# A change to a kernel

A Trainium2 kernel in raw Bass. Each change is traced through the code before it is run; then its result is given, and at the end why.

## The inputs

From the reference program:

~~~python
D_MODEL = 2048
BATCH = 1
SEQ = 256
DEPTH = 1
HEAD_DIM = 128
N_MIX_HEADS = D_MODEL // HEAD_DIM
NSA_HEADS = N_MIX_HEADS // 2
NSA_KV_GROUPS = 2
NSA_HPG = NSA_HEADS // NSA_KV_GROUPS
NSA_CMP_STRIDE = 16
NSA_CMP_LEN = 2 * NSA_CMP_STRIDE
NSA_SEL_BLOCK = 64
NSA_TOPN = 16
NSA_WINDOW = 512
NSA_FORCE_BONUS = 1.0e4
MOBA_HEADS = N_MIX_HEADS - NSA_HEADS
MOBA_BLOCK = 256
MOBA_TOPK = 3
Q_BLK = 64
MEM_LEN = 256
XA_HEADS = 4
XA_DIM = 128
PEER_HEADS = 8
PEER_NKEYS = 128
PEER_NEXPERTS = PEER_NKEYS * PEER_NKEYS
PEER_QDIM = 256
PEER_TOPK = 16
PEER_TOK_BLK = 128
DN_ALPHA = (2 * DEPTH) ** 0.25
DN_BETA = (8 * DEPTH) ** -0.25
LN_EPS = 1e-5
NSA_Q_COLS = NSA_HEADS * HEAD_DIM
NSA_KV_COLS = NSA_KV_GROUPS * HEAD_DIM
NSA_GATE_COLS = NSA_HEADS * 3
MOBA_COLS = MOBA_HEADS * HEAD_DIM
IN_SPLITS = [NSA_Q_COLS] + [NSA_KV_COLS] * 6 + [NSA_GATE_COLS] + [MOBA_COLS] * 3
IN_COLS = sum(IN_SPLITS)
kernel_name = 'nsa_moba_peer_deepnorm_hybrid'
def setup_inputs(seed: int = 0) -> dict:
    key = jax.random.key(seed)
    ks = jax.random.split(key, 24)
    nrm = lambda k, shape, s: jax.random.normal(k, shape, jnp.float32) * s
    L = DEPTH
    return {
        'x': nrm(ks[0], (BATCH, SEQ, D_MODEL), 1.0),
        'mem': nrm(ks[1], (BATCH, MEM_LEN, D_MODEL), 1.0),
        'w_in': nrm(ks[2], (L, D_MODEL, IN_COLS), D_MODEL ** -0.5),
        'cmp_pe_k': nrm(ks[3], (L, NSA_CMP_LEN, HEAD_DIM), 0.1),
        'cmp_w1_k': nrm(ks[4], (L, NSA_CMP_LEN, HEAD_DIM, HEAD_DIM), (NSA_CMP_LEN * HEAD_DIM) ** -0.5),
        'cmp_w2_k': nrm(ks[5], (L, HEAD_DIM, HEAD_DIM), HEAD_DIM ** -0.5),
        'cmp_pe_v': nrm(ks[6], (L, NSA_CMP_LEN, HEAD_DIM), 0.1),
        'cmp_w1_v': nrm(ks[7], (L, NSA_CMP_LEN, HEAD_DIM, HEAD_DIM), (NSA_CMP_LEN * HEAD_DIM) ** -0.5),
        'cmp_w2_v': nrm(ks[8], (L, HEAD_DIM, HEAD_DIM), HEAD_DIM ** -0.5),
        'w_out': nrm(ks[9], (L, NSA_Q_COLS + MOBA_COLS, D_MODEL), DN_BETA * (NSA_Q_COLS + MOBA_COLS) ** -0.5),
        'ln1_g': 1.0 + nrm(ks[10], (L, D_MODEL), 0.01),
        'ln1_b': nrm(ks[11], (L, D_MODEL), 0.01),
        'xa_wq': nrm(ks[12], (L, D_MODEL, XA_HEADS * XA_DIM), D_MODEL ** -0.5),
        'xa_wkv': nrm(ks[13], (L, D_MODEL, 2 * XA_HEADS * XA_DIM), D_MODEL ** -0.5),
        'xa_wo': nrm(ks[14], (L, XA_HEADS * XA_DIM, D_MODEL), DN_BETA * (XA_HEADS * XA_DIM) ** -0.5),
        'ln2_g': 1.0 + nrm(ks[15], (L, D_MODEL), 0.01),
        'ln2_b': nrm(ks[16], (L, D_MODEL), 0.01),
        'peer_wq': nrm(ks[17], (L, D_MODEL, PEER_HEADS * PEER_QDIM), D_MODEL ** -0.5),
        'peer_subkeys': nrm(ks[18], (L, PEER_HEADS, 2, PEER_NKEYS, PEER_QDIM // 2), (PEER_QDIM // 2) ** -0.5),
        'peer_u': nrm(ks[19], (L, PEER_NEXPERTS, D_MODEL), D_MODEL ** -0.5),
        'peer_v': nrm(ks[20], (L, PEER_NEXPERTS, D_MODEL), DN_BETA),
        'ln3_g': 1.0 + nrm(ks[21], (L, D_MODEL), 0.01),
        'ln3_b': nrm(ks[22], (L, D_MODEL), 0.01),
    }
def setup_inputs(seed=0):
    import zlib
    import numpy as np
    out = dict(_drawn_inputs(seed))
    spreads = {}
    factors = {'cmp_pe_k': 7.832, 'ln3_g': 5.529, 'ln3_b': 5.651}
    for name, (base, spread) in spreads.items():
        noise = np.random.default_rng([zlib.crc32(name.encode()), seed]).standard_normal(out[name].shape)
        drawn = base * np.exp(spread * noise) if base else spread * noise
        out[name] = __import__('jax').numpy.asarray(drawn.astype(out[name].dtype))
    for name, factor in factors.items():
        out[name] = (out[name] * factor).astype(out[name].dtype)
    return out
~~~

## The kernel

This version passes the check below. Parts that the changes do not touch are left out, as marked.

~~~python
from contextlib import ExitStack
import concourse.bass as bass
from concourse import mybir
F32 = mybir.dt.float32
F32R = mybir.dt.float32r
U32 = mybir.dt.uint32
ALU = mybir.AluOpType
ACT = mybir.ActivationFunctionType
AX_X = mybir.AxisListType.X
P = 128
T = 256
TT = T // P
D = 2048
KO = D // P
NQ = D // 512
# ... lines 16 to 19 left out
XA_H = 4
# ... lines 21 to 37 left out
S_PQ = 77
# ... lines 39 to 47 left out
R = 4
# ... lines 49 to 55 left out
ND = 192
# ... lines 57 to 60 left out
N_NQ, N_GATE, N_MQK, N_XK, N_XQ, N_PQ, N_U = 8, 16, 17, 33, 37, 41, 57
# ... lines 62 to 66 left out
A_XO = A_H1 + XA_H
# ... lines 68 to 93 left out
def build(nc, a):
    with ExitStack() as ctx:
# ... lines 96 to 99 left out
        bank = [ctx.enter_context(nc.psum_tensor(f"bank{i}", [P, 512], F32)) for i in range(8)]
        with ExitStack() as c0:
            ring_raw = sb("ring_raw", [P, R, 2048], c=c0)
            ring_hi = sb("ring_hi", [P, R, 2048], F32R, c0)
            ring_lo = sb("ring_lo", [P, R, 2048], F32R, c0)
            act_split = sb("act_split", [P, KO, 2, T], F32R, c0)
# ... lines 106 to 115 left out
        ident = sb("ident", [P, P])
# ... lines 117 to 131 left out
        hres = sb("hres", [P, TT, D])
# ... lines 133 to 160 left out
        with ExitStack() as c1:
            gb = sb("gb", [P, 2, D], c=c1)
            mem_raw = sb("mem_raw", [P, KO, T], c=c1)
            xk = sb("xk", [P, XA_H, T], c=c1)
            with ExitStack() as c2:
                pq_first = sb("pq_first", [P, 2, 2048], F32R, c2)
# ... lines 167 to 182 left out
        h2T = sb("h2T", [P, KO, ND])
# ... lines 184 to 212 left out
        actT_hi, actT_lo = act_split[:, :, 0, :], act_split[:, :, 1, :]
# ... lines 214 to 243 left out
        landed = [sem(f"landed{r}") for r in range(R)]
# ... lines 245 to 247 left out
        hi_ready = sem("hi_ready")
        lo_ready = sem("lo_ready")
        slots_done = sem("slots_done")
# ... lines 251 to 260 left out
        dve_nb = sem("dve_nb")
# ... lines 262 to 267 left out
        act_hi = sem("act_hi")
        act_lo = sem("act_lo")
# ... lines 270 to 300 left out
        ln_ready = sem("ln_ready")
        ht_done = sem("ht_done")
# ... lines 303 to 341 left out
        h2_ready = sem("h2_ready")
# ... lines 343 to 355 left out
        def _(sp):
            for q in range(4):
                k, c = slice(4 * q, 4 * q + 4), slice(512 * q, 512 * q + 512)
                sp.dma_start(act_raw[:, k, :], a["xT"][:, k, :]).then_inc(x_landed[q], 16)
                for r in range(2):
                    sp.dma_start(ring_raw[:, r, c], a["stream"][r][:, c]).then_inc(first_landed[r][q], 16)
            for s in range(2, R):
                sp.dma_start(ring_raw[:, s, :], a["stream"][s]).then_inc(landed[s], 16)
            for s in range(R, S_U0):
                sp.wait_ge(lo_ready, s - R + 1)
                sp.dma_start(ring_raw[:, s % R, :], a["stream"][s]).then_inc(landed[s % R], 16)
# ... lines 367 to 371 left out
            sp.wait_ge(lo_ready, S_U0)
            for x in range(RP):
                if x == R:
                    sp.wait_ge(slots_done, S_U0)
# ... lines 376 to 394 left out
            for n, t in enumerate((1, 0)):
                for j in range(NQ):
                    sp.wait_ge(ln_ready, 16 + NQ * n + j + 1)
                    cols = slice(j * 512, (j + 1) * 512)
                    sp.dma_start(a["out"].rearrange("(t p) d -> p t d", p=P)[:, t, cols], hres[:, t, cols]).then_inc(stored, 16)
            sp.wait_ge(stored, 16 * TT * NQ)
        @block.gpsimd
        def _(pool):
            st = Steps(pool, pool_step)
            st.done(pool.memset(ident[:], 0.0))
# ... lines 405 to 410 left out
            st.done(pool.affine_select(out=ident[:], in_=ident[:], compare_op=ALU.not_equal, fill=1.0, base=0,
# ... lines 412 to 422 left out
            pool.wait_ge(act_lo, A_X)
            pool.dma_start(pe_raw[:], a["peT"]).then_inc(const_landed, 16)
            pool.dma_start(w2[:], a["w2"]).then_inc(const_landed, 16)
            for u in range(UNITS):
                pool.wait_ge(r_ready, u + 1)
                for t, (c0, c1) in enumerate(((0, P), (P, 384))):
                    pool.tensor_scalar(z[:, u % DEEP, c0:c1], z[:, u % DEEP, c0:c1], rr[:, u % DEEP, t:t + 1], None,
                                       ALU.mult).then_inc(p_ready, 1)
            pool.wait_ge(act_lo, A_MIX)
            pool.dma_start(hres[:], a["x"]).then_inc(res_landed, 16)
            pool.dma_start(mem_raw[:], a["memT"]).then_inc(mem_landed, 16)
            for k in range(2):
                if k:
# ... lines 436 to 441 stand in the diff
            pool.iota(iota_row[:], [[1, P]], base=0, channel_multiplier=0, allow_small_or_imprecise_dtypes=True).then_inc(consts, 1)
            pool.wait_ge(slots_done, S_U0)
            for half in range(2):
                pool.dma_start(hrow[half * NS:(half + 1) * NS, :], hres[NS:P, 1, :]).then_inc(hrow_landed, 16)
            pool.wait_ge(eix_ready, 1)
            for half in range(2):
                pool.dma_start(eidx[half * NS:(half + 1) * NS, :],
                               eix[NS:P, half * GATHERS:(half + 1) * GATHERS]).then_inc(eidx_landed, 16)
            pool.wait_ge(eidx_landed, 32)
            for n in range(2 * GATHERS):
                if n >= BUFS:
# ... lines 453 to 466 left out
        def _(pe):
            PASSES = ((0, 0), (0, 1), (1, 0))
            ring = (ring_hi, ring_lo)
            act = (actT_hi, actT_lo)
            def block_slot(s, n, lap=None, fresh=None, tiles=(0, KO)):
                if tiles[0] == 0 and s > 1:
                    pe.wait_ge(lo_ready, s + 1 if lap is None else lap + (s + 1))
                for k in range(*tiles):
                    if fresh and k % 4 == 0:
                        pe.wait_ge(act_lo, fresh[k // 4])
                    if s < 2 and k % 4 == 0:
                        if k < 12:
                            pe.wait_ge(first_lo, k // 2 + s + 1)
                        else:
                            pe.wait_ge(lo_ready, s + 1)
                    hi, lo = (pq_first[:, w] if s == S_PQ else ring[w][:, s % R] for w in range(2))
                    pe.matmul(bank[n % 2][:, :], hi[:, k * P:(k + 1) * P], act_split[:, k].rearrange("p c t -> p (c t)"),
                              start=(k == 0), stop=False, skip_group_check=True)
                    last = pe.matmul(bank[n % 2][:, 0:T], lo[:, k * P:(k + 1) * P], actT_hi[:, k, :], start=False,
                                     stop=(k == KO - 1), skip_group_check=True)
                if tiles[1] == KO:
                    last.then_inc(slots_done, 1)
            def row_slot(s, q, nq, outs, fresh=None):
                r = s % R
                pe.wait_ge(lo_ready, s + 1)
                if fresh:
                    pe.wait_ge(act_lo, fresh)
                for t in range(TT):
                    for j in range(4):
                        k = 4 * q + j
                        for n, (x, w) in enumerate(PASSES):
                            last = pe.matmul(outs[t][:, :], act[x][:, k, t * P:(t + 1) * P],
                                             ring[w][:, r, j * 512:(j + 1) * 512],
                                             start=(q == 0 and j == 0 and n == 0),
                                             stop=(q == nq - 1 and j == 3 and n == 2))
                last.then_inc(slots_done, 1)
            def pair(m):
                return bank[2 + 2 * (m % 2)], bank[3 + 2 * (m % 2)]
            for q in range(4):
                for n in range(2):
                    block_slot(S_KC + n, n, fresh=(1, 2, 3, 4) if n == 0 else None, tiles=(4 * q, 4 * q + 4))
            for n in range(2, 8):
                pe.wait_ge(tb_out, n - 1)
                block_slot(S_KC + n, n)
# ... lines 511 to 525 left out
            for b in range(NSA_H):
                pe.wait_ge(tb_out, N_NQ + b - 1)
                block_slot(S_NQ + b, N_NQ + b)
# ... lines 529 to 535 left out
            block_slot(S_GATE, N_GATE)
# ... lines 537 to 541 left out
            for t in range(TT):
                last = pe.transpose(bank[7][:, t * P:(t + 1) * P], gateT[:, t * P:(t + 1) * P], ident[:])
# ... lines 544 to 574 left out
            def turn(u):
# ... lines 576 to 578 left out
                for i in range(3):
                    last = pe.transpose(bank[6 + u % 2][:, i * P:(i + 1) * P], z[:, u % DEEP, i * P:(i + 1) * P], ident[:])
                last.then_inc(pt_done, 1)
            def weigh(u):
# ... lines 583 to 589 left out
                if kind == 0:
                    pe.matmul(out[:, 0:T], vcm[:, h, :], pcT[:], start=True, stop=False, skip_group_check=True)
                pe.wait_ge(pt_out, u + 1)
                pe.matmul(out[:, 0:T], vN[:, 0, vcol:vcol + P], pT[:, u % 2, 0:T], start=(kind == 2), stop=False,
                          skip_group_check=True)
                pe.matmul(out[:, P:T], vN[:, 1, vcol:vcol + P], pT[:, u % 2, T:384], start=False, stop=True,
                          skip_group_check=True).then_inc(pv_done, 1)
            done = 0
            def moba_blocks(upto):
                nonlocal done
                while done < min(upto, 2 * MOBA_H):
                    pe.wait_ge(tb_out, N_MQK + done - 1)
                    block_slot(S_MQK + done, N_MQK + done)
# ... lines 603 to 623 left out
            for j in range(NQ):
                if j >= 2:
                    pe.wait_ge(dve_nb, 2 * (j - 1))
                for q in range(4):
                    row_slot(S_WOUT + 4 * j + q, q, 4, pair(3 + j), fresh=A_X + HEAD_QUARTERS.index(q) + 1 if j == 0 else None)
            for b in range(XA_H):
                pe.wait_ge(tb_out, N_XK + b - 1)
                block_slot(S_XK + b, N_XK + b, fresh=[A_MIX + 1 + q for q in range(4)] if b == 0 else None)
            pe.wait_ge(dve_nb, 6)
            def turn_residual(kq, banks, ready):
                pe.wait_ge(ln_ready, ready)
                for t in range(TT):
                    for i in range(4):
                        k = 4 * kq + i
                        last = pe.transpose(bank[banks[t]][:, i * P:(i + 1) * P], hres[:, t, k * P:(k + 1) * P], ident[:])
                    last.then_inc(ht_done, 1)
            for q in range(4):
                row_slot(S_XV + q, q, 4, pair(7))
                if q == 0:
                    pe.wait_ge(dve_nb, 8)
                if q >= 2:
                    pe.wait_ge(act_lo, A_MEM + 2 * (q - 1))
                turn_residual(q, HT_BANKS[q % 2], 2 * (q + 1))
            def turn_weights(h):
# ... lines 648 to 650 left out
                for kb in range(2):
                    for t in range(TT):
                        c = kb * T + t * P
                        last = pe.transpose(bank[6 + h % 2][:, c:c + P], xp[:, h, t * T + kb * P:t * T + kb * P + P], ident[:])
# ... lines 655 to 661 left out
            for b in range(XA_H):
                pe.wait_ge(tb_out, N_XQ + b - 1)
                block_slot(S_XQ + b, N_XQ + b, fresh=[A_MEM + 2 * (q + 1) for q in range(4)] if b == 0 else None)
# ... lines 665 to 670 left out
            for h in range(XA_H):
# ... lines 672 to 674 left out
                if h >= 2:
                    pe.wait_ge(act_lo, A_H1 + h - 1)
                for kb in range(2):
                    last = pe.matmul(bank[h % 2][:, 0:T], xv[:, kb, h * HD:(h + 1) * HD], xpT[:, h % 2, kb * T:(kb + 1) * T],
                                     start=(kb == 0), stop=(kb == 1))
                last.then_inc(xo_done, 1)
            pe.wait_ge(act_lo, A_XO)
            for t in range(TT):
                for j in range(NQ):
                    r = (S_XO + j) % R
                    if t == 0:
                        pe.wait_ge(lo_ready, S_XO + j + 1)
                    for i in range(4):
                        for n, (x, w) in enumerate(PASSES):
                            last = pe.matmul(bank[XO_BANKS[t][j]][:, :], act[x][:, i, t * P:(t + 1) * P],
# ... lines 690 to 705 stand in the diff
            for t in range(TT):
                for b in range(16):
                    last = pe.matmul(bank[4 * t + b // 4][:, (b % 4) * P:(b % 4 + 1) * P], pq[:, b, t * P:(t + 1) * P],
                                     subk[:, b, :], start=True, stop=True)
                last.then_inc(key_psum, 1)
            pe.wait_ge(key_out, 4)
            pe.wait_ge(h2_ready, 8)
            def early_slot(k, tiles=(0, KO)):
                if tiles[0] == 0:
                    pe.wait_ge(tb_out, N_U + k - 1)
                    pe.wait_ge(x_part[k % RP], 16 * (k // RP + 1))
                for ko in range(*tiles):
                    last = pe.matmul(bank[(N_U + k) % 2][:, 0:ND], experts[:, k % RP, ko * P:(ko + 1) * P], h2T[:, ko, :],
                                     start=(ko == 0), stop=(ko == KO - 1))
                if tiles[1] == KO:
# ... lines 721 to 723 left out
            for t in range(TT):
                pe.wait_ge(pick_ready, t + 1)
                for c in range(3):
                    last = pe.transpose(bank[2 + t][:, c * P:(c + 1) * P], pick[:, t, c].rearrange("p h k -> p (h k)"), ident[:])
# ... lines 728 to 741 left out
            def split_products(c, hi, lo, whole, j, first, final, fresh=False):
                rest = bank[C_BANK + j]
                pe.matmul(whole[:, :], w_split[:, c, 0:P], hi, start=first, stop=False, skip_group_check=True)
                pe.matmul(whole[:, :], w_split[:, c, ND:ND + P], hi, start=False, stop=False, skip_group_check=True)
                pe.matmul(rest[:, :], w_split[:, c, ND + P:ND + 2 * P], hi, start=fresh, stop=False, skip_group_check=True)
                pe.matmul(whole[:, :], w_split[:, c, 0:P], lo, start=False, stop=final, skip_group_check=True)
                return pe.matmul(rest[0:ND - P, :], w_split[:, c, P:ND], lo, start=False, stop=final, skip_group_check=True)
            def rest_products(c, hi, lo, j):
                rest = bank[C_BANK + j]
                pe.matmul(rest[:, :], w_split[:, c, ND + P:ND + 2 * P], hi, start=False, stop=False, skip_group_check=True)
                return pe.matmul(rest[0:ND - P, :], w_split[:, c, P:ND], lo, start=False, stop=(c == 7), skip_group_check=True)
            def whole_products(c, hi, lo, whole, first, final):
                pe.matmul(whole[:, :], w_split[:, c, 0:P], hi, start=first, stop=False, skip_group_check=True)
                pe.matmul(whole[:, :], w_split[:, c, ND:ND + P], hi, start=False, stop=False, skip_group_check=True)
                return pe.matmul(whole[:, :], w_split[:, c, 0:P], lo, start=False, stop=final, skip_group_check=True)
            pe.wait_ge(idx_out, 2)
            for c in range(N_EARLY):
                pe.wait_ge(w_ready, c + 1)
                pe.wait_ge(split_lo, c + 1)
                hi, lo = split(c)
                final = c == N_EARLY - 1
                for j in V0_LAST if final else V0_FIRST:
# ... lines 764 to 767 left out
                    cols = slice(j * 512, (j + 1) * 512)
                    last = split_products(c % 8, hi[:, cols], lo[:, cols], bank[V0_BANKS[j]], j, c == 0, final, c == 0)
# ... lines 770 to 772 left out
            def folded(j):
                pe.wait_ge(c_out, j + 1)
                if j >= 2:
                    pe.wait_ge(dve_nb, 16 + j - 1)
                cols = slice(j * 512, (j + 1) * 512)
# ... lines 778 to 784 left out
            for g in range(EARLY_G, GROUPS_P):
                for i in range(8):
# ... lines 787 to 793 left out
                    if i < U_SPLIT:
# ... lines 795 to 798 left out
                        hi, lo = split(m)
                        for ko in range(KO):
                            w = slice(ko * P, (ko + 1) * P)
                            pe.matmul(b[:, 0:2 * ND], hi[:, w], h2_split[:, ko].rearrange("p c t -> p (c t)"), start=(ko == 0),
                                      stop=False, skip_group_check=True)
                            last = pe.matmul(b[:, 0:ND], lo[:, w], h2_split[:, ko, 0, :], start=False, stop=(ko == KO - 1),
                                             skip_group_check=True)
                        last.then_inc(split_used, 1)
                    else:
                        tile, landing, count = raw_slot(2 * N_EARLY + PER_G * (g - EARLY_G) + i)
                        pe.wait_ge(landing, 16 * count)
                        for ko in range(KO):
                            last = pe.matmul(b[:, 0:ND], tile[:, ko * P:(ko + 1) * P], h2T[:, ko, :], start=(ko == 0),
                                             stop=(ko == KO - 1))
                        last.then_inc(u_done, 1)
                for j in range(NQ):
                    pe.wait_ge(v_out, 4 + max(0, NQ * (g - EARLY_G) + j - 1))
                    if g == GROUPS_P - 1 and j == NQ - 1:
                        break
                    for half in range(2):
                        m = split_v(g, 2 * j + half)
                        pe.wait_ge(split_lo, m + 1)
                        hi, lo = split(m)
# ... lines 822 to 847 left out
        def _(act):
            st = Steps(act, act_step)
            def high(s, lap=None):
                r, laps = s % R, 16 * (s // R + 1)
                act.wait_ge(landed[r], laps if lap is None else lap * (16 // R) + laps)
                if s == S_PQ:
                    act.copy(pq_first[:, 0], ring_raw[:, r, :]).then_inc(hi_ready, 1)
                    return
                if lap is not None:
                    act.wait_ge(slots_done, lap + (s - AHEAD))
                elif s >= R:
                    act.wait_ge(slots_done, s - AHEAD)
                act.copy(ring_hi[:, r, :], ring_raw[:, r, :]).then_inc(hi_ready, 1)
# ... lines 861 to 863 left out
            def rows_out(s, m, dst):
                act.wait_ge(slots_done, s + 1)
                for t in range(TT):
                    act.copy(dst(t), bank[2 + 2 * (m % 2) + t][:, :]).then_inc(act_nb, 1)
            def block_cross(s, n, scale=None):
                act.wait_ge(slots_done, s + 1)
# ... lines 870 to 876 left out
            for k in range(4):
                q = slice(4 * k, 4 * k + 4)
                act.wait_ge(x_landed[k], 16)
                act.copy(actT_hi[:, q, :], act_raw[:, q, :]).then_inc(act_hi, 1)
                c = slice(512 * k, 512 * k + 512)
                for r in range(2):
                    act.wait_ge(first_landed[r][k], 16)
                    act.copy(ring_hi[:, r, c], ring_raw[:, r, c]).then_inc(first_hi if k < 3 else hi_ready, 1)
            for s in range(2, AHEAD):
                high(s)
            for n in range(8):
                high(n + AHEAD)
                if n == 0:
                    act.wait_ge(act_lo, A_X)
# ... lines 891 to 894 left out
            def quarters_out(kv):
                act.wait_ge(quarter_psum, kv + 1)
                act.copy(quarters[:, kv, :], bank[6 + kv][:, 0:P]).then_inc(quarter_ready, 1)
# ... lines 898 to 904 left out
            act.copy(kcT[:], bank[6][:, 128:160]).then_inc(kc_ready, 1)
# ... lines 906 to 922 left out
            for b in range(2):
                act.wait_ge(vc_psum, b + 1)
                act.copy(vcm[:, 4 * b:4 * b + 4, :].rearrange("p h d -> p (h d)"), bank[4 + b][:, :]).then_inc(vc_ready, 1)
            act.wait_ge(pct_psum, 1)
            act.copy(pcT[:], bank[7][:, 0:T]).then_inc(pct_ready, 1)
# ... lines 928 to 933 left out
            def turned_out(u):
# ... lines 935 to 937 left out
                act.copy(pT[:, u % 2, :], bank[6 + u % 2][:, 0:384]).then_inc(pt_out, 1)
            def out_of_bank(u):
                h, i, kind = units[u][2], u // 3, u % 3
                if kind:
                    act.wait_ge(pv_done, u + 1)
                    act.copy(heads[:, h, :], bank[3 if kind == 2 else 2][:, 0:T]).then_inc(head_out, 1)
# ... lines 944 to 952 left out
            for u in range(UNITS + 2):
# ... lines 954 to 961 left out
                if u == UNITS - 2:
                    act.wait_ge(slots_done, S_WOUT)
                    for k in HEAD_QUARTERS[:2]:
                        q = slice(4 * k, 4 * k + 4)
                        act.wait_ge(head_out, 8)
                        act.copy(actT_hi[:, q, :], heads[:, q, :]).then_inc(act_hi, 1)
            for k in HEAD_QUARTERS[2:]:
                q = slice(4 * k, 4 * k + 4)
                act.wait_ge(head_out, 16)
                act.copy(actT_hi[:, q, :], heads[:, q, :]).then_inc(act_hi, 1)
            for s in range(S_WOUT, S_XK):
                high(s + AHEAD)
                if s >= S_XK - 4:
                    k = s - (S_XK - 4)
                    q = slice(4 * k, 4 * k + 4)
                    act.wait_ge(mem_landed, 16)
                    act.wait_ge(slots_done, s + 1)
                    act.copy(actT_hi[:, q, :], mem_raw[:, q, :]).then_inc(act_hi, 1)
# ... lines 980 to 985 left out
            def residual_high(kq, first):
                for t in range(TT):
                    act.wait_ge(ht_done, first + 2 * kq + t + 1)
                    act.copy(actT_hi[:, 4 * kq:4 * kq + 4, t * P:(t + 1) * P],
                             bank[HT_BANKS[kq % 2][t]][:].rearrange("p (k t) -> p k t", k=4)).then_inc(act_hi, 1)
            for q in range(4):
                high(S_XV + q + AHEAD)
                act.wait_ge(slots_done, S_XV + q + 1)
# ... lines 994 to 1005 left out
            def weights_out(h):
# ... lines 1007 to 1009 left out
                act.copy(xpT[:, h % 2, :], bank[6 + h % 2][:, :]).then_inc(xt_out, 1)
            cross_exp(2)
            weights_out(0)
            cross_exp(3)
            for h in range(1, XA_H + 1):
                if h < XA_H:
                    weights_out(h)
                if h:
                    act.wait_ge(xo_done, h)
                    act.copy(actT_hi[:, h - 1, :], bank[(h - 1) % 2][:, 0:T]).then_inc(act_hi, 1)
            high(S_XO + 3)
            high(S_PQ)
# ... lines 1022 to 1041 stand in the diff
                block_cross(S_PQ + b, N_PQ + b)
            act.wait_ge(key_psum, 1)
            for i in range(4):
                act.copy(sc[:, 4 * i:4 * i + 4, :].rearrange("p b k -> p (b k)"), bank[i][:, :]).then_inc(key_out, 1)
            def early_activation(k):
                act.wait_ge(u_done, k + 1)
                act.activation(early_chunk(k), bank[(N_U + k) % 2][:, 0:ND], ACT.Gelu_apprx_tanh).then_inc(tb_out, 1)
            for k in range(CHOICE_S):
                early_activation(k)
                if k == CHOICE_S - 4:
                    for t in (1, 0):
                        act.wait_ge(tv_ready, TT - t)
                        act.activation(pick[:, t, 2], tv[:, t], ACT.Exp).then_inc(te_done, 1)
                if k == CHOICE_S - 2:
                    for t in range(TT):
                        act.wait_ge(idx_psum, t + 1)
                        act.copy(idxT[:, :, t * P:(t + 1) * P],
                                 bank[2 + t][:, 0:384].rearrange("p (c t) -> p c t", c=3)).then_inc(idx_out, 1)
            for n in range(QUADS):
# ... lines 1061 to 1065 left out
                act.copy(stage[:, b, :, q4 * QUAD:(q4 + 1) * QUAD],
# ... lines 1067 to 1076 left out
            def split_high(m):
# ... lines 1078 to 1083 left out
                act.copy(split(m)[0], tile).then_inc(split_hi, 1)
            def w_high(c):
# ... lines 1086 to 1088 left out
                act.copy(w_split[:, c % 8, 2 * ND:2 * ND + NS], wt[:, c % 2, P:ND])
                act.copy(w_split[:, c % 8, 0:ND], wt[:, c % 2, :]).then_inc(w_hi, 1)
# ... lines 1091 to 1105 left out
            for m in range(N_EARLY):
                if m + 2 < N_EARLY:
                    w_high(m + 2)
                if m == H2_AT:
                    act.wait_ge(wt_ready, 4 * 8)
                    for n in range(2):
                        k = slice(8 * n, 8 * n + 8)
                        act.copy(h2_split[:, k, 0, :], h2T[:, k, :]).then_inc(h2_hi, 1)
                split_high(m + RH)
            for g in range(EARLY_G, GROUPS_P):
                for i in range(8):
# ... lines 1117 to 1119 left out
                    act.copy(ga[:, i % 2, :], bank[(N_U + i) % 2][:, ND:2 * ND]).then_inc(cross_out, 1)
# ... lines 1121 to 1126 left out
                for i in range(8):
# ... lines 1128 to 1132 left out
                    if g == GROUPS_P - 1 and i % 2:
# ... lines 1134 to 1137 left out
                        act.copy(accC[:, i // 2 * 512:(i // 2 + 1) * 512], bank[C_BANK + i // 2][:, :]).then_inc(c_out, 1)
            deviation(4, slice(1, 2))
            deviation(5, slice(0, 1))
        @block.vector
        def _(dve):
            st = Steps(dve, dve_step)
            def low(s, lap=None):
                r = s % R
                dve.wait_ge(hi_ready, s + 1 if lap is None else lap + (s + 1))
                if s == S_PQ:
                    part((pq_first[:, 0], pq_first[:, 1]), ring_raw[:, r, :]).then_inc(lo_ready, 1)
                    return
                dve.tensor_tensor(ring_lo[:, r, :], ring_raw[:, r, :], ring_hi[:, r, :].bitcast(F32),
                                  ALU.subtract).then_inc(lo_ready, 1)
# ... lines 1152 to 1155 left out
            def part(ap, src):
                return dve.tensor_tensor(ap[1], src, ap[0].bitcast(F32), ALU.subtract)
            for k in range(4):
                q = slice(4 * k, 4 * k + 4)
                dve.wait_ge(act_hi, k + 1)
                part((actT_hi[:, q, :], actT_lo[:, q, :]), act_raw[:, q, :]).then_inc(act_lo, 1)
                c = slice(512 * k, 512 * k + 512)
                for r in range(2):
                    if k < 3:
                        dve.wait_ge(first_hi, 2 * k + r + 1)
                    else:
                        dve.wait_ge(hi_ready, r + 1)
                    part((ring_hi[:, r, c], ring_lo[:, r, c]), ring_raw[:, r, c]).then_inc(first_lo if k < 3 else lo_ready, 1)
            for s in range(2, AHEAD):
                low(s)
            dve.wait_ge(act_lo, A_X)
            st.done(dve.memset(cmpT[:, :, T:], 0.0))
            dve.wait_ge(consts, 1)
            dve.tensor_reduce(join[:], ident[:].rearrange("p (j n) -> p n j", j=4), AX_X, ALU.add).then_inc(join_ready, 1)
# ... lines 1175 to 1225 left out
            dve.tensor_tensor(thn(zc), thn(zc), wide(mc), ALU.subtract).then_inc(zc_ready, 1)
# ... lines 1227 to 1284 left out
            def add_rows(s, bank0, j, scale, nb, stat):
                for t in range(TT):
                    h = hres[:, t, j * 512:(j + 1) * 512]
                    dve.scalar_tensor_tensor(out=h, in0=h, scalar=scale, in1=bank[bank0 + t][:, :], op0=ALU.mult,
                                             op1=ALU.add).then_inc(dve_nb, 1)
                if stat:
                    dve.wait_ge(dve_nb, nb)
                    for t in range(TT):
                        st.done(dve.bn_stats(stats[:, t, j, :], hres[:, t, j * 512:(j + 1) * 512]))
            def norm(gains, n, meanwhile=()):
# ... lines 1295 to 1306 left out
                for j in range(NQ + 1):
# ... lines 1308 to 1310 left out
                    if j < NQ:
                        c = slice(j * 512, (j + 1) * 512)
                        for t in range(TT):
                            st.done(dve.scalar_tensor_tensor(out=hres[:, t, c], in0=hres[:, t, c], scalar=mv2[:, t, 0:1],
                                                             in1=gains[:, 0, c], op0=ALU.subtract, op1=ALU.mult))
                    if j:
                        c = slice((j - 1) * 512, j * 512)
                        dve.wait_ge(dve_step, marked)
                        for t in range(TT):
                            dve.scalar_tensor_tensor(out=hres[:, t, c], in0=hres[:, t, c], scalar=rstd[:, t:t + 1],
                                                     in1=gains[:, 1, c], op0=ALU.mult, op1=ALU.add).then_inc(ln_ready, 1)
                    if spare and j in (0, 2):
                        spare.pop(0)()
            def add_folded(j):
                h = hres[:, 1, j * 512:(j + 1) * 512]
                dve.wait_ge(back_ready, j + 1)
                dve.scalar_tensor_tensor(out=h, in0=h, scalar=ALPHA, in1=bank[j % 2][:, :], op0=ALU.mult,
                                         op1=ALU.add).then_inc(dve_nb, 1)
                dve.wait_ge(dve_nb, 16 + j + 1)
                st.done(dve.bn_stats(stats[:, 1, j, :], h))
            def residual_low(kq, hi_first):
                for t in range(TT):
                    dve.wait_ge(act_hi, hi_first + 2 * kq + t + 1)
                    sl = (slice(None), slice(4 * kq, 4 * kq + 4), slice(t * P, (t + 1) * P))
                    part((actT_hi[sl], actT_lo[sl]),
                         bank[HT_BANKS[kq % 2][t]][:].rearrange("p (k t) -> p k t", k=4)).then_inc(act_lo, 1)
            for n, k in enumerate(HEAD_QUARTERS):
                q = slice(4 * k, 4 * k + 4)
                dve.wait_ge(act_hi, A_X + n + 1)
                part((actT_hi[:, q, :], actT_lo[:, q, :]), heads[:, q, :]).then_inc(act_lo, 1)
            for j in range(NQ):
                for q in range(4):
                    s = S_WOUT + 4 * j + q
                    low(s + AHEAD)
                    if j == NQ - 1:
                        k = slice(4 * q, 4 * q + 4)
                        dve.wait_ge(act_hi, A_MIX + q + 1)
                        part((actT_hi[:, k, :], actT_lo[:, k, :]), mem_raw[:, k, :]).then_inc(act_lo, 1)
                dve.wait_ge(slots_done, s + 1)
                dve.wait_ge(res_landed, 16)
                add_rows(s, 2 + 2 * ((3 + j) % 2), j, ALPHA, 2 * (j + 1), True)
            def second_block():
                block_sum(N_XK + 1, xk[:, 1, :])
                low(S_XK + 1 + AHEAD)
            norm(gb, 1, [lambda: low(S_XK + AHEAD), lambda: block_sum(N_XK, xk[:, 0, :]), second_block])
            for b in range(2, XA_H):
                low(S_XK + b + AHEAD)
                if b < XA_H - 1:
                    block_sum(N_XK + b, xk[:, b, :])
            for q in range(4):
                low(S_XV + q + AHEAD)
# ... lines 1362 to 1369 left out
            for b in range(XA_H):
                low(S_XQ + b + AHEAD)
# ... lines 1372 to 1387 left out
            for h in range(XA_H):
                dve.wait_ge(act_hi, A_H1 + h + 1)
                part((actT_hi[:, h, :], actT_lo[:, h, :]), bank[h % 2][:, 0:T]).then_inc(act_lo, 1)
            def add_half(t, j):
                dve.wait_ge(slots_done if t else xo_first, S_XO + j + 1 if t else j + 1)
                h = hres[:, t, j * 512:(j + 1) * 512]
                dve.scalar_tensor_tensor(out=h, in0=h, scalar=ALPHA, in1=bank[XO_BANKS[t][j]][:, :], op0=ALU.mult,
                                         op1=ALU.add).then_inc(dve_nb, 1)
                dve.wait_ge(dve_nb, 8 + 4 * t + j + 1)
# ... lines 1397 to 1402 left out
                st.settle()
                dve.reciprocal(rstd[:, t:t + 1], rstd[:, t:t + 1]).then_inc(var_ready, 1)
            def centred(t, j, gains):
                h = hres[:, t, j * 512:(j + 1) * 512]
                st.done(dve.scalar_tensor_tensor(out=h, in0=h, scalar=mv2[:, t, 0:1], in1=gains[:, 0, j * 512:(j + 1) * 512],
                                                 op0=ALU.subtract, op1=ALU.mult))
                return st.n
            def scaled(t, j, gains, mark, turn):
                h = hres[:, t, j * 512:(j + 1) * 512]
                dve.wait_ge(dve_step, mark)
                dve.wait_ge(rstd_ready, turn)
                dve.scalar_tensor_tensor(out=h, in0=h, scalar=rstd[:, t:t + 1], in1=gains[:, 1, j * 512:(j + 1) * 512],
# ... lines 1415 to 1424 stand in the diff
            for j in range(1, NQ):
                add_half(0, j)
            half_variance(0)
            add_half(1, 0)
            dve.wait_ge(gb_landed, 64)
            marks = [centred(0, j, gb) for j in range(2)]
            for j in range(NQ):
                scaled(0, j, gb, marks[j], 2)
                if j + 2 < NQ:
# ... lines 1434 to 1457 stand in the diff
                    low(S_PQ + b + R)
            def best16(n, values, top, index):
                for b in range(n):
                    st.done(dve.max(top(b, 0), values(b)))
                st.settle()
                for b in range(n):
                    st.done(dve.max_index(index(b, 0), top(b, 0), values(b)))
                for b in range(n):
                    st.done(dve.match_replace(values(b), top(b, 0), values(b), TAKEN))
                st.settle()
                for b in range(n):
                    st.done(dve.max(top(b, 1), values(b)))
                st.settle()
                for b in range(n):
                    st.done(dve.max_index(index(b, 1), top(b, 1), values(b)))
# ... lines 1473 to 1500 left out
            for t in (1, 0):
# ... lines 1502 to 1519 left out
                dve.tensor_tensor(tv[:, t], tv[:, t], spread(gsum[:, t]), ALU.subtract).then_inc(tv_ready, 1)
# ... lines 1521 to 1548 left out
            for c in (0, P):
                st.done(dve.tensor_tensor(fold[:, c:c + NS], ident[:, 0:NS], ident[:, NS:P], ALU.add))
# ... lines 1551 to 1564 left out
            def split_low(m):
                hi, lo = split(m)
                dve.wait_ge(split_hi, m + 1)
                dve.tensor_tensor(lo, raw_slot(split_slot(m))[0], hi.bitcast(F32), ALU.subtract).then_inc(split_lo, 1)
# ... lines 1569 to 1576 left out
            def w_low(c):
                dve.wait_ge(w_hi, c + 1)
                w, whole = w_split[:, c % 8, :], wt[:, c % 2, :]
                dve.tensor_tensor(w[:, ND:2 * ND], whole, w[:, 0:ND].bitcast(F32), ALU.subtract).then_inc(w_ready, 1)
            def gather_experts(g, j):
                cols = slice(j * 512, (j + 1) * 512)
                dve.wait_ge(split_used, split_v(g, 2 * j + 1) + 1)
                dve.wait_ge(v_out, 4 + max(0, NQ * (g - EARLY_G - 1) + j + 1))
                dve.tensor_tensor(hres[:, 0, cols], hres[:, 0, cols], bank[2 + j % 2][:, :], ALU.add).then_inc(v_out, 1)
            def last_norm(t, turn):
                dve.wait_ge(gb_landed, 96)
                marks = [centred(t, j, gb3) for j in range(2)]
                for j in range(NQ):
                    scaled(t, j, gb3, marks[j], turn)
                    if j + 2 < NQ:
                        marks.append(centred(t, j + 2, gb3))
# ... lines 1593 to 1601 left out
            for m in range(N_EARLY):
# ... lines 1603 to 1610 left out
                if m == H2_AT + 1:
                    for n in range(2):
                        k = slice(8 * n, 8 * n + 8)
                        dve.wait_ge(h2_hi, n + 1)
                        part((h2_split[:, k, 0, :], h2_split[:, k, 1, :]), h2T[:, k, :]).then_inc(h2_lo, 1)
                gathers(IN_G + IN_LOADING + IN_V0 * (m + 1) // N_EARLY)
            for n, j in enumerate(V0_LAST):
                if n < NQ - 1:
# ... lines 1619 to 1621 left out
                h = hres[:, 0, j * 512:(j + 1) * 512]
# ... lines 1623 to 1627 left out
            for g in range(EARLY_G, GROUPS_P):
# ... lines 1629 to 1646 left out
                for i in range(8):
                    if last_group and i == 7:
                        add_folded(NQ - 1)
                        half_variance(1)
                        last_norm(1, 4)
                    if i % 2:
                        j = i // 2
                        gather_experts(g, j)
                        if last_group:
                            dve.wait_ge(v_out, 4 + NQ * (LATE_G - 1) + j + 1)
                            st.done(dve.bn_stats(stats[:, 0, j, :], hres[:, 0, j * 512:(j + 1) * 512]))
                            if 0 < j < NQ - 1:
                                add_folded(j - 1)
                    if last_group and i == 6:
                        add_folded(NQ - 2)
                    if i + RH < 8 or not last_group:
                        split_low(split_v(g, i + RH))
                    gathers(before + IN_LATE_U + (IN_LATE - IN_LATE_U) * (i + 1) // 8)
            half_variance(0)
            last_norm(0, 5)
# ... lines 1667 to 1673 stand in the diff
C_BANK = 4
def causal_units():
    units = []
    for h in range(NSA_H):
        g = h // (NSA_H // GROUPS)
        units.append((B_NQ + h, B_KS + g, h, g * HD))
        units.append((B_NQ + h, B_KW + g, h, 256 + g * HD))
        units.append((B_MQ + 2 * h, B_MQ + 2 * h + 1, NSA_H + h, 512 + h * HD))
    return units
def lay_out(x):
    import numpy as np
    f = {k: np.asarray(v) for k, v in x.items()}
    def columns(w):
        n = w.shape[1] // P
        return w.reshape(KO, P, n, P).transpose(2, 1, 0, 3).reshape(n, P, KO * P)
# ... lines 1689 to 1697 left out
    stream[S_GATE].reshape(P, KO, P)[:, :, 0:24] = c["gl"].reshape(KO, P, 24).transpose(1, 0, 2)
# ... lines 1699 to 1707 left out
    stream[S_XO:S_PQ] = rows(f["xa_wo"][0])
    stream[S_PQ:S_U0] = columns(f["peer_wq"][0])
    u = f["peer_u"][0].reshape(GROUPS_P, 8, P, KO, P).transpose(0, 1, 4, 3, 2).reshape(GROUPS_P, 8, P, 2048)
    v = f["peer_v"][0].reshape(GROUPS_P, 2, 4, P, NQ, 512).transpose(0, 4, 1, 3, 2, 5).reshape(GROUPS_P, 8, P, 2048)
# ... lines 1712 to 1717 left out
    turned = lambda z: np.ascontiguousarray(z[0].T.reshape(KO, P, T).transpose(1, 0, 2))
    return {
        "stream": stream,
        "w1": w1,
        "xT": turned(f["x"]),
        "memT": turned(f["mem"]),
# ... lines 1724 to 1729 left out
        **{f"ln{i}_{n}": np.ascontiguousarray(f[f"ln{i}_{n}"][0]) for i in (1, 2, 3) for n in "gb"},
# ... lines 1731 to 1741 left out
~~~

## The check

Each version is built for the chip and then run in the instruction-level simulator with its race detector on. The run must end, and the outputs must be finite and agree with the reference within bounds. A version can fail by a data race, a semaphore race, a deadlock, NaN or inf, wrong values, a read of memory that it has not written, or a refusal by the build. The simulator fills memory that was never written with NaN and refuses most reads of bytes that still belong to an earlier tile. The race detector takes semaphore waits and drains, with what follows from them, as order. Queue order serves between TensorE's matmuls and transposes, except in the row-tile case below; on another engine it does not order a compute instruction's write after an earlier compute instruction's read, whatever the distance. It also counts as data races, when nothing orders them, two engines on one PSUM bank and 32-partition quadrant, reads included; two matmuls from different row tiles of one tiling mode into one bank and quadrant; and two Pool instructions in which different Q7 cores both read or both write the same 16 partitions, the cores being counted from each operand's start partition. A wait on an engine's compute instruction covers its earlier compute instructions. Most reads of SBUF or PSUM bytes last written under another tensor's name are refused, padding included.

## Change 1, to the kernel above

~~~diff
--- before.py
+++ after.py
@@ -436,6 +436,11 @@
                     pool.wait_ge(ln_ready, 8)
                 for j, name in enumerate((f"ln{k + 1}_g", f"ln{k + 1}_b")):
                     pool.dma_start(gb[:, j, :], a[name].partition_broadcast(P)).then_inc(gb_landed, 16)
+            pool.wait_ge(lo_ready, S_PQ + 1)
+            for s in range(S_PQ + 1, S_PQ + R):
+                pool.wait_ge(hi_ready, s + 1)
+                pool.tensor_tensor(ring_lo[:, s % R, :], ring_raw[:, s % R, :], ring_hi[:, s % R, :].bitcast(F32),
+                                   ALU.subtract).then_inc(lo_ready, 1)
             pool.wait_ge(ln_ready, 16)
             pool.wait_ge(slots_done, S_PQ + 1)
             pool.dma_start(subk[:], a["subkT"]).then_inc(subk_landed, 16)
@@ -690,16 +695,45 @@
                                              ring[w][:, r, i * 512:(i + 1) * 512], start=(i == 0 and n == 0),
                                              stop=(i == 3 and n == 2))
                     last.then_inc(slots_done if t else xo_first, 1)
-            for t in range(TT):
+            def turn_half(t, q):
+                pe.wait_ge(ln_ready, 8 + 4 * t + q + 1)
+                if t and q >= 2:
+                    pe.wait_ge(act_lo, A_XO + q - 1)
+                    pe.wait_ge(h2_ready, q - 1)
+                for i in range(4):
+                    k = 4 * q + i
+                    last = pe.transpose(bank[PQ_BANKS[t][q]][:, i * P:(i + 1) * P], hres[:, t, k * P:(k + 1) * P], ident[:])
+                last.then_inc(ht_done, 1)
+            def half_slot(b, t, q):
+                out = bank[(N_PQ + b) % 2]
+                if q == 0 and t == 0:
+                    pe.wait_ge(lo_ready, S_PQ + b + 1)
+                    pe.wait_ge(dve_nb, 8 + 4 + XO_BANKS[1].index((N_PQ + b) % 2) + 1)
+                if b == 0:
+                    pe.wait_ge(act_lo, A_XO + 4 * t + q + 1)
+                hi, lo = (pq_first[:, w] if b == 0 else ring[w][:, (S_PQ + b) % R] for w in range(2))
+                tokens = slice(t * P, (t + 1) * P)
+                for k in range(4 * q, 4 * q + 4):
+                    pe.matmul(out[:].rearrange("p (c t) -> p c t", c=2)[:, :, tokens], hi[:, k * P:(k + 1) * P],
+                              act_split[:, k, :, tokens], start=(t == 0 and k == 0), stop=False, skip_group_check=True)
+                    last = pe.matmul(out[:, tokens], lo[:, k * P:(k + 1) * P], actT_hi[:, k, tokens], start=False,
+                                     stop=(k == KO - 1), skip_group_check=True)
+                if t and q == 3:
+                    last.then_inc(slots_done, 1)
+            for q in range(4):
+                turn_half(0, q)
+            for q in range(4):
+                half_slot(0, 0, q)
+            for q in range(4):
+                half_slot(1, 0, q)
+            for q in range(4):
+                turn_half(1, q)
+            for b in range(2):
                 for q in range(4):
-                    pe.wait_ge(ln_ready, 8 + 4 * t + q + 1)
-                    for i in range(4):
-                        k = 4 * q + i
-                        last = pe.transpose(bank[XO_BANKS[t][q]][:, i * P:(i + 1) * P], hres[:, t, k * P:(k + 1) * P], ident[:])
-                    last.then_inc(ht_done, 1)
-            for b in range(16):
+                    half_slot(b, 1, q)
+            for b in range(2, 16):
                 pe.wait_ge(tb_out, N_PQ + b - 1)
-                block_slot(S_PQ + b, N_PQ + b, fresh=[A_XO + n for n in HALF_LOW] if b == 0 else None)
+                block_slot(S_PQ + b, N_PQ + b)
             pe.wait_ge(tb_out, N_U)
             pe.wait_ge(dve_nb, 16)
             pe.wait_ge(subk_landed, 16)
@@ -1022,20 +1056,25 @@
             deviation(2, slice(0, 1))
             for b in range(1, 4):
                 high(S_PQ + b)
+            def turned(t, q):
+                return bank[PQ_BANKS[t][q]][:].rearrange("p (k t) -> p k t", k=4)
             def turned_high(t, q):
+                act.wait_ge(ht_done, 8 + 4 * t + q + 1)
+                act.copy(actT_hi[:, 4 * q:4 * q + 4, t * P:(t + 1) * P], turned(t, q)).then_inc(act_hi, 1)
+            def turned_whole(t, q):
                 n = (P, ND - P)[t]
-                act.wait_ge(ht_done, 8 + 4 * t + q + 1)
-                turned = bank[XO_BANKS[t][q]][:].rearrange("p (k t) -> p k t", k=4)
-                act.copy(actT_hi[:, 4 * q:4 * q + 4, t * P:(t + 1) * P], turned).then_inc(act_hi, 1)
-                act.copy(h2T[:, 4 * q:4 * q + 4, t * P:t * P + n], turned[:, :, 0:n]).then_inc(h2_ready, 1)
+                act.wait_ge(act_lo, A_XO + 4 * t + q + 1)
+                act.copy(h2T[:, 4 * q:4 * q + 4, t * P:t * P + n], turned(t, q)[:, :, 0:n]).then_inc(h2_ready, 1)
             act.wait_ge(slots_done, S_PQ)
-            turned_high(0, 0)
-            turned_high(0, 1)
+            for q in range(4):
+                turned_high(0, q)
             deviation(3, slice(1, 2))
-            turned_high(0, 2)
-            turned_high(0, 3)
+            for q in range(4):
+                turned_whole(0, q)
             for q in range(4):
                 turned_high(1, q)
+            for q in range(4):
+                turned_whole(1, q)
             for b in range(16):
                 if b and b + AHEAD < 16:
                     high(S_PQ + b + AHEAD)
@@ -1415,10 +1454,9 @@
                                          op0=ALU.mult, op1=ALU.add).then_inc(ln_ready, 1)
             def half_low(t, q):
                 dve.wait_ge(act_hi, A_XO + 4 * t + q + 1)
-                dve.wait_ge(h2_ready, 4 * t + q + 1)
                 sl = (slice(None), slice(4 * q, 4 * q + 4), slice(t * P, (t + 1) * P))
                 part((actT_hi[sl], actT_lo[sl]),
-                     bank[XO_BANKS[t][q]][:].rearrange("p (k t) -> p k t", k=4)).then_inc(act_lo, 1)
+                     bank[PQ_BANKS[t][q]][:].rearrange("p (k t) -> p k t", k=4)).then_inc(act_lo, 1)
             low(S_XO + 3)
             add_half(0, 0)
             low(S_PQ)
@@ -1434,24 +1472,20 @@
                     marks.append(centred(0, j + 2, gb))
             for j in range(1, NQ):
                 add_half(1, j)
+            half_low(0, 0)
             half_variance(1)
-            half_low(0, 0)
             half_low(0, 1)
-            marks = [centred(1, j, gb) for j in range(2)]
-            scaled(1, 0, gb, marks[0], 3)
+            marks = [centred(1, 0, gb)]
             half_low(0, 2)
-            scaled(1, 1, gb, marks[1], 3)
-            marks.append(centred(1, 2, gb))
-            half_low(1, 0)
-            scaled(1, 2, gb, marks[2], 3)
-            marks.append(centred(1, 3, gb))
-            half_low(1, 1)
-            scaled(1, 3, gb, marks[3], 3)
+            marks.append(centred(1, 1, gb))
             half_low(0, 3)
-            half_low(1, 2)
-            half_low(1, 3)
-            for b in range(1, R):
-                low(S_PQ + b)
+            for j in range(NQ):
+                scaled(1, j, gb, marks[j], 3)
+                if j + 2 < NQ:
+                    marks.append(centred(1, j + 2, gb))
+            for q in range(4):
+                half_low(1, q)
+            dve.wait_ge(lo_ready, S_PQ + R)
             for b in range(16):
                 block_sum(N_PQ + b, pq[:, b, :])
                 if b + R < 16:
@@ -1667,7 +1701,7 @@
 HT_BANKS = ((6, 7), (2, 3))
 HEAD_QUARTERS = (0, 2, 1, 3)
 XO_BANKS = ((2, 3, 4, 5), (1, 0, 6, 7))
-HALF_LOW = (4, 5, 7, 8)
+PQ_BANKS = ((2, 3, 4, 5), (6, 7, 2, 3))
 V0_BANKS = (2, 3, 0, 1)
 V0_FIRST = (0, 1, 2, 3)
 V0_LAST = (3, 2, 0, 1)
~~~

### Trace

1. Hunks in order.
 - Pool: waits for `lo_ready` S_PQ+1, then for s = 78, 79, 80 waits on `hi_ready`, subtracts into `ring_lo` and increments `lo_ready`. This sits ahead of the `subk` DMA.
 - PE: `turn_half` uses PQ_BANKS. `half_slot` runs blocks b = 0, 1 by token half in banks 1 and 0. `block_slot` now starts at b = 2.
 - ACT: `turned_high` is split from `turned_whole`, which writes `h2T` and increments `h2_ready`.
 - DVE: `half_low` loses its `h2_ready` wait and reads PQ_BANKS. The normalisation of t = 1 is reordered. The low splits of blocks 1 to 3 become `dve.wait_ge(lo_ready, S_PQ + R)`.
 - Constants: HALF_LOW is removed and PQ_BANKS is added.

2. Pool split, counter. Does `lo_ready` with two incrementing engines become ambiguous? DVE's `low(S_PQ)` brings it to 78. Pool first waits for 78, then adds three: 79, 80, 81. DVE's next increment is `low(S_PQ + b + R)`, slot 81, after its wait for 81. The writers take turns through waits, so each value has one source.

3. Pool split, data. S_PQ = 77 and R = 4, so slots 78, 79, 80 use ring entries 2, 3, 0. Their previous `ring_lo` contents belong to slots 74, 75, 76, which PE reads with PASSES (0,1). Pool waits for `hi_ready` 79, and ACT's `high(78)` waits for `slots_done` s - AHEAD. AHEAD's definition is left out, but ACT's own overwrite of `ring_hi` in the same entry needs slot 74 finished, and the same wait gives Pool that order. DVE's earlier writes are covered by `lo_ready` 78. SP refills `ring_raw` entry 2 with slot 82 only at `lo_ready` 79, which is Pool's own completion and follows ACT's read. DVE's later overwrite at `low(82)` follows its wait for 81.

4. Operands on Pool: three SBUF tensors at partition 0, no PSUM, fp32 arithmetic with an F32R output as in DVE's `low`. Each core works on the same 16 partitions for every operand. The Trainium skill does not forbid a two-input elementwise subtract on GpSimd; it says that it is slower.

5. Could Pool's new waits block something? Before them Pool has `ln_ready` 8 and the `gb` DMAs, which are issued already. `hi_ready` 79 to 81 comes from `high(S_PQ + b)`, after `deviation(2, ...)`; those need landed data, which SP issues at `lo_ready` 75 to 77, and finished XO slots. Nothing there depends on Pool's later work. `subk` still follows `slots_done` 78.

6. PE, `turn_half(0, q)`: banks 2, 3, 4, 5 after `ln_ready` 9 to 12. `scaled(0, q)` on DVE comes after `add_half(0, 0..3)`, the last readers of those banks.

7. `half_slot(0, 0, q)`: N_PQ = 41, so the bank is 1. XO_BANKS[1].index(1) = 0, and the wait is `dve_nb` 13, which is `add_half(1, 0)`, the reader of bank 1. For b = 1 the bank is 0, index 1, `dve_nb` 14, `add_half(1, 1)`. Both waits match. The dropped `tb_out` 40 and 41 waits protected older blocks in banks already reused by XO, so these replace them.

8. Does splitting the accumulation break the written bits? At t = 0, k = 0, start is set on columns 0–127 and 256–383. On PSUM, the Trainium skill says `first_mm` clears the whole 2 KiB bank for the written quadrants. At t = 1 columns 128–255 and 384–511 have clear bits, so the first unflagged matmul overwrites and the next ones add. Blocks 0 and 1 alternate in different banks, and no other start hits bank 1 or 0 between. The out view `p (c t) -> p c t` matches column c*256 + t of `block_slot`, and the lo product goes to columns 0–255 as before.

9. Data for `half_slot`: b = 0 waits `act_lo` A_XO + 4t + q + 1, one per `half_low`. b = 1 at t = 0 follows b = 0's four waits; at t = 1 it follows b = 0's second half. Weights: `pq_first` at `lo_ready` 78, entry 2 at 79. `slots_done` rises once per block, b = 0 then b = 1, so 78 still means all reads of `pq_first` are over before `subk` is loaded.

10. `turn_half(1, q)`: banks 6, 7, 2, 3. Banks 6 and 7 were read by `add_half(1, 2)` and `(1, 3)`, before `scaled(1, 0)`, so `ln_ready` 13 covers them. Banks 2 and 3 hold turned (0,0), (0,1): q = 2 waits `act_lo` A_XO + 1 and `h2_ready` 1, q = 3 waits A_XO + 2 and 2. That covers DVE's read and both ACT reads.

11. Can ACT and DVE meet in one bank after `dve.wait_ge(h2_ready, ...)` is gone? `half_low` waits for `act_hi`, the end of `turned_high`; `turned_whole` waits for `act_lo` A_XO + 4t + q + 1, the end of that same `half_low`. The three reads are serial per bank.

12. SBUF writes: `turned_high(1, q)` and `half_low(1, q)` fill tokens 128–255 only after `turn_half(1, q)`, which PE runs behind its `half_slot` reads of tokens 0–127; the bytes are disjoint as well. Old XO reads ended at `slots_done` 77, which ACT awaits and DVE inherits through `act_hi`.

13. Deadlock trial. `half_low(0, 0)` needs `turned_high(0, 0)`, which needs `ht_done` 9, which needs `ln_ready` 9: already given. `half_variance(1)` then feeds `deviation(3)`, which follows four `turned_high` with no need of DVE beyond `ln_ready` 12. `scaled(1, q)` gets `rstd_ready` 3. `turned_whole(0, 3)` needs `half_low(0, 3)`, placed before the scaled loop. `turned_high(1, 0)` needs PE past `half_slot(1, 0, 3)`, which needs only Pool's `lo_ready` 79. No cycle appears.

14. Marks: the list gets centred(1,0) and centred(1,1) before the loop, then j + 2 = 2, 3 are appended; indices 0 to 3 exist when used. `mv2` is settled in `half_variance(1)` before the first centred.

15. Later reuse: `slots_done` 78 no longer implies `h2_ready` 8. `turned_whole(1, q)` reads banks 6, 7, 2, 3, while blocks b ≥ 2 use banks 1 and 0. The key products on all banks follow `tb_out` 57, whose block sums need ACT's cross copies, queued behind `turned_whole(1, 3)`; PE waits for `h2_ready` 8 before it reads `h2T`. `h2T`'s old writes for (0, 0) and (0, 1) already preceded the t = 1 `gb` reads and PE's `pq_first` reads, and the new ones come later, so a fresh overlap with those is likely not introduced.

16. Weighing: no fault found. The riskiest access is the t = 1 transposes into banks 2 and 3, closed by `pe.wait_ge(h2_ready, q - 1)` with the `act_lo` wait; next is Pool's `ring_lo` write, closed by `pool.wait_ge(hi_ready, s + 1)`. The forecast is a pass, with doubt left for unseen lines.

Verdict before the run: it passes the check (chance of passing: 82 in 100).

### Result

The version passed the check. It also gave the right result on a Trainium2 chip.

## Why change 1 passed

A near version failed with a data race:

~~~text
PsumBankConflict: PSUM bank conflict (core 0): Activation READ(bank3) and the earlier DVE READ(bank3) both use PSUM bank 3, partitions 0-31, and nothing orders them: the earlier instruction is DVE instruction #375 and engine Activation is only synchronized with DVE instructions through #374.
Prior Instruction I-15251 : DVE TensorTensor wait:S[act_hi]>=26 out=[dt.float32r@act_split_set+2304:[[8192, 128], [512, 4], [1, 128]]] in=[dt.float32@bank3_set:[[512, 128], [1, 512]], dt.float32@act_split_set+2048:[[8192, 128], [512, 4], [1, 128]]] op=AluOpType.subtract  update:S[act_lo]++1
[cut]
~~~

From that version to this one:

~~~diff
--- before.py
+++ after.py
@@ -1064,4 +1064,5 @@
             def turned_whole(t, q):
                 n = (P, ND - P)[t]
+                act.wait_ge(act_lo, A_XO + 4 * t + q + 1)
                 act.copy(h2T[:, 4 * q:4 * q + 4, t * P:t * P + n], turned(t, q)[:, :, 0:n]).then_inc(h2_ready, 1)
             act.wait_ge(slots_done, S_PQ)
@@ -1073,4 +1074,5 @@
             for q in range(4):
                 turned_high(1, q)
+            for q in range(4):
                 turned_whole(1, q)
             for b in range(16):
~~~

The weakest place is the PSUM banks that ACT and DVE both read. Each turned bank has three reads: `turned_high`, `half_low` and `turned_whole`. The old kernel kept the engines apart with `dve.wait_ge(h2_ready, 4 * t + q + 1)`, which made DVE follow both ACT copies. The change drops that wait and moves the second copy after the DVE read, so the order must run the other way: `act.wait_ge(act_lo, A_XO + 4 * t + q + 1)`.

The near version lacked that line. Its DVE instruction writes `act_split_set+2304`, which is 4*512 + 256: k = 4, low half, token 0. It reads bank 3 and increments `act_lo`, so it is `half_low(0, 1)`; `act_hi` >= 26 then gives A_XO = 24. The ACT read of bank 3 is not printed; likely it is `turned_whole(0, 1)`, since `turned_high(0, 1)` precedes the DVE read and `turned_high(1, 3)`, with `turned_whole(1, 3)` behind it on ACT, follows it through PE's waits. With the added line, that copy waits for `act_lo` 26, which this very subtract completes. The other line that differs, a second `for q in range(4):`, only moves the t = 1 calls of `turned_whole` behind all four `turned_high(1, q)`, and does not order this t = 0 pair.

The rule comes from the message and the check: two engines on one bank and quadrant need an order, reads included. The Trainium skill agrees, giving a measured `PSUM_COLLISION` for ScalarE-read with VectorE-read. This version was right on the chip; the near version on a chip is not run.

The trace in hindsight. Step 11 decided it: it names both waits that make the three reads of a bank serial, and the near version's message shows what the second prevents. Step 13 has a false "only": `half_slot(1, 0, 3)` "needs only Pool's `lo_ready` 79". The printed code also makes `half_slot(1, 0, 0)` wait for `dve_nb` 8 + 4 + 1 + 1 = 14, and the `half_slot(0, 0, q)` before it wait for `act_lo` A_XO + 1 to A_XO + 4. Those come from `add_half(1, 1)` and `half_low(0, 0..3)`, all queued on DVE before the scaled loop, so no cycle follows. Step 3 leans on AHEAD and step 15 on the block copies and on the placement of `h2T`, all left out. The pass settles those doubts for the simulator.

To carry over. When a change drops a wait that ordered two engines' reads of one PSUM bank and moves one of the reads behind the other, check that a wait, new or already there, orders every such pair in the opposite direction, since ScalarE and VectorE reads of one bank and quadrant can also collide when nothing orders them.
